# A change to a kernel

A Trainium2 kernel in raw Bass. Each change is traced through the code before it is run; then its result is given, and at the end why.

## The inputs

From the reference program:

~~~python
D_MODEL = 1024
BATCH = 1
SEQ = 512
DEPTH = 1
SB_HEADS = 8
SB_HEAD_DIM = 64
SB_WIDTH = SB_HEADS * SB_HEAD_DIM
SB_BLOCK = 128
POOL_WINDOWS = (2, 4, 8, 16)
POOL_GROUPS = 4
POOL_GROUP_DIM = 64
POOL_WIDTH = POOL_GROUPS * POOL_GROUP_DIM
GM_GROUPS = 4
GM_GROUP_DIM = 64
GM_WIDTH = GM_GROUPS * GM_GROUP_DIM
GM_CHUNK = 128
N_BRANCH = 3
D_FF = 4 * D_MODEL
RMS_EPS = 1e-6
IN_SIZES = (SB_WIDTH, SB_WIDTH, SB_WIDTH, POOL_WIDTH, GM_WIDTH, GM_WIDTH, N_BRANCH * D_MODEL)
D_IN = sum(IN_SIZES)
IN_SPLITS = tuple(int(s) for s in np.cumsum(IN_SIZES)[:-1])
GRID_W = 64
CTX_LEN = 256
N_MOD = 6
DIFF_HEADS = 4
DIFF_DH = 64
DIFF_VD = 2 * DIFF_DH
ATTN_WIDTH = DIFF_HEADS * DIFF_VD
HY_WIDTH = D_MODEL - ATTN_WIDTH
HY_ORDER = 2
HY_DIRS = 2
HY_EMB_DIM = 33
HY_BANDS = (HY_EMB_DIM - 1) // 2
HY_FILTER_ORDER = 64
HY_DECAY_TARGET = 1e-2
HY_FAST_DECAY_PCT = 0.3
HY_SLOW_DECAY_PCT = 1.5
Q_COLS = DIFF_HEADS * 2 * DIFF_DH
K_COLS = Q_COLS
V_COLS = ATTN_WIDTH
D_FF_2 = 2816
def setup_inputs(seed=0):
    out = dict(first_inputs(seed))
    for name, value in second_inputs(seed + 1).items():
        if name != "x":
            out[name + "_2"] = value
    return out
def setup_inputs(seed=0):
    import zlib
    import numpy as np
    out = dict(_drawn_inputs(seed))
    spreads = {}
    factors = {'gm_gain': 4.725,
     'b_spatial': 3.06,
     'ctx_2': 5.292,
     'c_ctx_2': 3.176,
     'b_mod_2': 7.126,
     'norm_mix_2': 8.0,
     'norm_ffn_2': 8.0,
     'lam_q1_2': 64.0,
     'lam_k1_2': 8.0,
     'lam_q2_2': 23.056,
     'lam_k2_2': 8.0,
     'subln_2': 40.313,
     'hy_conv_b_2': 43.025,
     'hy_b1_2': 3.642,
     'hy_b2_2': 2.741,
     'hy_freq_2': 8.0,
     'hy_norm_2': 39.978,
     'ffn_conv_b_2': 44.365,
     'final_norm_2': 2.799}
    for name, (base, spread) in spreads.items():
        noise = np.random.default_rng([zlib.crc32(name.encode()), seed]).standard_normal(out[name].shape)
        drawn = base * np.exp(spread * noise) if base else spread * noise
        out[name] = __import__('jax').numpy.asarray(drawn.astype(out[name].dtype))
    for name, factor in factors.items():
        out[name] = (out[name] * factor).astype(out[name].dtype)
    return out
~~~

## The kernel

This version passes the check below. Parts that the changes do not touch are left out, as marked.

~~~python
import numpy as np
import concourse.bass as bass
from concourse import mybir
from concourse.alu_op_type import AluOpType as ALU
from contextlib import ExitStack
F32 = mybir.dt.float32
F32R = mybir.dt.float32r
ACT = mybir.ActivationFunctionType
P = 128
S = 512
D = 1024
CHUNK = 2048
UNIT = 1024
SLOTS = 4
RAWS = 4
# ... lines 16 to 23 left out
def plan():
    out = []
    def pack(blocks, kind="w"):
        cur, n = [], 0
        for b in blocks:
            cur.append(b)
            n += b[3]
            if n == CHUNK:
                out.append((kind, cur))
                cur, n = [], 0
        if cur:
            out.append((kind, cur))
    def colmajor(name, c0, nm, kt=8):
        return [(name, k * P, c0 + m * P, P) for m in range(nm) for k in range(kt)]
    def wide(name, c0, n, ks, w=512):
        return [(name, k * P, c0 + j * w, w) for j in range(n) for k in ks]
    pack(colmajor("w_in", 1536, 4))
    pack(wide("w_in", 2048, 1, range(8), 256))
    pack(colmajor("w_in", 0, 8))
    pack(wide("w_in", 1024, 1, range(8)))
# ... lines 44 to 59 left out
    def with_spectrum(name, ks, order):
        pack(wide(name, 0, 2, ks))
        out.extend(("taps", [((order, e, k), 0, 0, 512) for k in range(4)]) for e in range(2))
    with_spectrum("w_out", range(8), 0)
    for hf in range(2):
# ... lines 65 to 71 left out
        if hf == 0:
            pack(wide("w_ff_out", 0, 2, range(16)))
            for i, ms in ((1, heavy), (4, heavy), (7, heavy), (9, light), (12, heavy)):
                out.insert(n0 + i, mod(ms.pop(0)))
        else:
            with_spectrum("w_ff_out", range(16, 32), 1)
# ... lines 78 to 81 left out
    pack(wide("w_in_2", 1024, 1, range(8)))
# ... lines 83 to 93 left out
    pack(wide("w_out_2", 0, 2, range(8)))
    for a, n in ((0, 12), (12, 10)):
        for m in range(a, a + n):
            pack([("ffn_w_up_2", k * P, o + m * P, P) for o in (0, 2816) for k in range(8)])
        pack(wide("ffn_w_down_2", 0, 2, range(a, a + n)))
# ... lines 99 to 133 left out
LOADS = list(RAW_AT)
# ... lines 135 to 138 left out
KT = range(8)
def unit(name, r, c, occ=0):
    return AT[name, r, c][occ][0]
class Waits:
    def __init__(self, engine, signal):
        self.engine, self.find, self.past = engine, signal, {}
    def wait_ge(self, name, n):
        s, before = self.find(name)
        if n > 0 and self.past.get(s.name, 0) < before + n:
            self.past[s.name] = before + n
            self.engine.wait_ge(s, before + n)
SHARED = {"sq": (("n1", 4), ("gm", 4), ("o", 8), ("nc", 2), ("nf", 8), ("s2", 16), ("n5", 4), ("o2", 8), ("dn", 9)),
          "sx": (("n2", 4), ("n3", 4)),
          "r": (("n1", 4), ("gm", 1), ("n2", 4), ("nc", 1), ("n3", 4), ("n5", 1)),
          "v": tuple((n, 8) for n in ("no", "nf", "n4", "nl")),
          "rt": (("n1", 4), ("gm", 1), ("no", 4), ("nc", 1), ("nf", 4), ("n5", 1), ("n4", 4), ("nl", 4)),
          "rx": (("n2", 4), ("n3", 4)),
          "xn": (("n1", 4), ("n2", 4), ("nc", 2), ("n3", 4), ("n5", 4), ("n4", 4)),
          "hi": (("n1", 8), ("n2", 8), ("nc", 2), ("n3", 8), ("n5", 4), ("n4", 16)),
          "lo": (("n1", 8), ("n2", 8), ("n3", 6), ("n5", 4), ("n4", 12)),
          "lp": (("nc", 2), ("n3", 2), ("n4", 4)),
          "zv": (("n3", 4), ("n4", 8)),
# ... lines 161 to 167 stand in the diff
          "p_score": (("p_sc", 24), ("p_ds", 16)),
          "p_weight": (("p_lk", 24), ("p_dt", 16)),
          "p_value": (("p_val", 24), ("p_dv", 16)),
          "p_narrow": (("p_ff", 32), ("p_up", 44)),
          "p_wide": (("p_o", 8), ("p_fo", 16), ("p_o2", 8), ("p_dn", 17)),
          "p_subn": (("p_sn", 4),),
          "high": (("qk_hi", 8), ("mx_hi", 4), ("ot_hi", 4), ("ef_hi", 4), ("g_hi", 12), ("ff_hi", 32), ("qk2_hi", 8),
                   ("ys_hi", 16), ("ug_hi", 22)),
          "low": (("qk_lo", 8), ("mx_lo", 4), ("ot_lo", 4), ("g_lo", 12), ("qk2_lo", 8)),
          "v_side": (("f_red", 21), ("tap_mul", 16), ("pg_pool", 4), ("gm_nv", 4), ("mx_z", 2)),
          "v_gate": (("eg_raw", 6), ("eg_mul", 4), ("ef_v", 8), ("g_mul", 18)),
# ... lines 179 to 182 left out
          "v_wide": (("o_y", 8), ("fo_y", 16), ("o2_v", 8), ("dn_v", 17)),
# ... lines 184 to 186 left out
          "a_first": (("proj_ev", 4), ("gmv_ev", 4), ("v_ev", 4), ("fo_c", 8)),
# ... lines 188 to 196 left out
BEFORE_IT.update({n: (kind, sum(k for _, k in names[:i]))
                  for kind, names in CHAINS.items() for i, (n, _) in enumerate(names)})
# ... lines 199 to 213 left out
def program(nc, a):
    ctx = ExitStack()
    with ctx:
        base = (nc.sbuf_base + 63) // 64 * 64
        names, sems, BANK = {}, {}, {}
        def at(name, kb, shape, dt=F32):
            names[name] = names.get(name, 0) + 1
            return nc.alloc_sbuf_tensor_at(f"{name}_{names[name]}", shape, dt, offset=base + int(kb * 1024))
        def signal(name):
            name, before = BEFORE_IT.get(name, (name, 0))
            if name not in sems:
                sems[name] = ctx.enter_context(nc.semaphore("s_" + name))
            return sems[name], before
        def sem(name):
            return signal(name)[0]
# ... lines 229 to 231 left out
        SPL = [at("spl", k, [P, 1280], F32R) for k in (10, 168)]
        WT = [at("wt", 3 * i, [P, 6, P]) for i in range(2)]
        HTh, HTl = at("HTh", 16, [P, 8, S], F32R), at("HTl", 32, [P, 8, S], F32R)
        TAB = [[at("tab", k, [P, 2, UNIT], F32R) for k in ks] for ks in ((128, 136), (32, 96))]
        RAW = [at("raw", 48 + 4 * i, [P, UNIT]) for i in range(RAWS)]
        WH = [at("wh", 64 + 4 * i, [P, UNIT], F32R) for i in range(SLOTS)]
        WL = [at("wl", 80 + 4 * i, [P, UNIT], F32R) for i in range(SLOTS)]
        FFh, FFl = at("FFh", 96, [P, 16, S], F32R), at("FFl", 128, [P, 16, S], F32R)
        QKh, QKl = at("QKh", 96, [P, 8, S], F32R), at("QKl", 112, [P, 8, S], F32R)
        MTh, MTl = QKh, QKl
        DELT, DEC = at("delt", 128, [P, CHUNK]), at("dec", 144, [P, CHUNK])
# ... lines 243 to 248 stand in the diff
        O2h, O2l = at("O2h", 128, [P, 4, S], F32R), at("O2l", 144, [P, 4, S], F32R)
        XO, SQO = at("xo", 136, [P, 4, S]), at("sqo", 128, [P, P])
        V2 = at("V2", 152, [P, 6, S])
        CS = at("cs", 152, [P, 2, S])
        EM = [[at("em", 164 + 3 * (2 * i + j), [P, 768]) for j in range(2)] for i in range(2)]
        U = at("U", 96, [P, 4, 1536])
        KF = [at("kf", 120 + 4 * i, [P, 2, S]) for i in range(2)]
        EDh, EDl = at("EDh", 152, [P, 4, S], F32R), at("EDl", 160, [P, 4, S], F32R)
        YS = [(at("ysh", k, [P, 2, S], F32R), at("ysl", k + 4, [P, 2, S], F32R)) for k in (0, 8, 168)]
        O3h, O3l = at("O3h", 152, [P, 4, S], F32R), at("O3l", 160, [P, 4, S], F32R)
        XN3, XN4 = at("xn3", 168, [P, 4, S]), at("xn4", 96, [P, 4, D])
# ... lines 260 to 271 left out
        SRT = at("smallring", 206.75, [P, 128])
        WPT = at("wpool", 207.25, [P, 2, 64])
        RD = at("rd", 207.25, [P, 32])
        PS = ctx.enter_context(nc.psum_tensor("PS", [P, 8, S], F32))
# ... lines 276 to 283 left out
        NF, N3, NC = SRT[:, 72:96], SRT[:, 0:16], SRT[:, 16:24]
        ND = [SRT[:, 96 + 8 * i:104 + 8 * i] for i in range(4)]
        N4, NL, N5 = SRT[:, 24:48], SRT[:, 48:72], SRT[:, 72:88]
        def T(k, n=S):
# ... lines 288 to 304 left out
        TAIL = {"w_out": unit("w_out", 0, S), "w_ff_out": unit("w_ff_out", 24 * P, S), "w_out_2": unit("w_out_2", 0, S),
# ... lines 306 to 346 left out
        def FO_OUT(hf, n, i):
            return 4 * n + i + 1 if hf == 0 else 8 + 2 * i + 1 if n else i + 1
        def tensor_program(engine):
# ... lines 350 to 354 left out
            turns = [tuple(range(8))]
            def bank(key, s, n, among=None):
                among = among or turns[0]
                i = place.get(among, -1) + 1
                place[among] = i
                b = among[i % len(among)]
                if drained[b] is not None:
                    e.wait_ge(drained[b][0], drained[b][1])
                drained[b] = (s, n)
                BANK[key] = b
                return b
# ... lines 366 to 375 left out
            def tp(out, in_):
                return nc.tensor.transpose(out, in_, IDENT)
            def weights(name, r, c, occ=0):
                u, o, n = AT[name, r, c][occ]
                if u != at_unit[0]:
                    assert u == at_unit[0] + 1
                    at_unit[0] = u
                    fresh[0] = u > 0
                    s, n_low = lows(u)
                    e.wait_ge(s, n_low)
                k = u % SLOTS
                return WH[k][:, o:o + n], WL[k][:, o:o + n]
# ... lines 388 to 404 left out
            def rehearse(n):
                for _ in range(n):
                    tp(PS[:, 7, 3 * P:4 * P], IDENT)
            e.wait_ge("ident", 1)
            rehearse(36)
            for i in range(4):
# ... lines 411 to 413 left out
                for k in KT:
                    if i == 0:
                        bank(("n1", k), "n1_lo", k + 1, tuple(range(8)))
                    m = tp(PS[:, BANK["n1", k], i * P:(i + 1) * P], Y[:, i, k * P:(k + 1) * P])
                    if i == 3:
                        m.then_inc(sem("p_n1"), 1)
            RING6, RING2 = tuple(range(6)), (6, 7)
            def first_group(key, s, n, c, done):
                b = bank(key, s, n, RING6)
# ... lines 423 to 433 left out
            def feature_group(key, s, n, c, ready, done):
                b = bank(key, s, n, RING6)
                for k in KT:
# ... lines 437 to 446 left out
            def first(k):
# ... lines 448 to 451 left out
                elif k < 12:
                    if k == 4:
                        for i in range(4):
                            bank(("gmv", i), "gmv_ev", i + 1, RING6)
                        for kk in KT:
# ... lines 457 to 459 left out
                else:
                    if k == 12:
                        for i in range(4):
                            bank(("v", i), "v_ev", V_TURN.index(i) + 1, RING6)
                    token_step("v", k - 12, 1024, S, "p_v", V_TURN)
            def filter_layer(l):
                b = bank(("filt", l), "f_red", 7 * l + 1, RING2)
# ... lines 467 to 473 left out
            def taps(i, o):
                n = 4 * i + 2 * o
                for d in range(2):
                    bank(("tap", n + d), "tap_mul", n + d + 1, RING2)
# ... lines 478 to 483 left out
            def mix(q):
                b = bank(("mix", q), *(("mx_lo", q + 1) if q < 2 else ("mx_z", q - 1)), RING2)
# ... lines 486 to 508 left out
            def scores(p):
                h, ss = SB[2 * p]
                c = h // 2
                for i in range(2):
                    bank(("z", 2 * p + i), "sb_e2", 2 * p + i + 1, ZB)
# ... lines 514 to 536 left out
            def values(p):
                h, ss = SB[2 * p]
                if ss[0] == 3:
                    bank(("o", h // 2), "ot_lo", h // 2 + 1, OB)
# ... lines 541 to 550 left out
            def early(f):
                g, part = divmod(f, 4)
                if part == 0:
                    bank(("eg", g), "eg_raw", g + 1, RING2)
# ... lines 555 to 577 left out
            for q in range(4):
                b = bank(("eb", q), "eg_mul", q + 1)
# ... lines 580 to 584 left out
            for m in range(EARLY):
                b = bank(("ef", m), "ef_v", 4 * m + 1)
# ... lines 587 to 590 left out
            for m in range(EARLY, 8):
                q = m - EARLY
                for g in range(3):
                    b = bank(("gate", q, g), "g_sig", 3 * q + g + 1)
                    for k in KT:
                        i = mm3(PS[:, b, :], weights("w_in", k * P, 2304 + g * D + m * P), HT(k), k == 0, k == 7)
                    i.then_inc(sem("p_gate"), 1)
                for g, (name, ks, o) in enumerate((("w_br_sb", 4, 0), ("w_br_pool", 2, 4), ("w_br_gm", 2, 6))):
                    b = bank(("branch", q, g), "g_mul", 3 * q + g + 1)
# ... lines 600 to 602 left out
            def wide(n, key, s, count, name, ks, x, done, ready=None, between=None):
                bs = [bank((key, 4 * n + i), s, count(i)) for i in range(4)]
                for j, k in enumerate(ks):
                    if between:
                        between(j)
                    wk = weights(name, k * P, n * S)
                    if ready:
                        e.wait_ge(*ready(j))
                    h, l = x(j)
                    for i in range(4):
                        m = mm3(PS[:, bs[i], :], (h[:, i * P:(i + 1) * P], l[:, i * P:(i + 1) * P]), wk, j == 0,
                                j == len(ks) - 1)
                        if j == len(ks) - 1:
                            m.then_inc(sem(done), 1)
            def rows(n, key, s, count, name, ks, x, done, ready=None, among=None, between=None, split=False):
# ... lines 618 to 620 left out
                def step(i, j, wk, part=0):
                    if j == 0:
                        bs.append(bank((key, 4 * n + i + part), s, count(i + part), among))
# ... lines 624 to 638 left out
                for i in range(4):
                    for part in parts(i):
                        for j in range(head, last + 1):
# ... lines 642 to 645 left out
                            if between:
                                between(i, j)
# ... lines 648 to 650 left out
            for n, half_of in ((0, wide), (1, rows)):
                half_of(n, "out", "o_sq", lambda i: 4 * n + i + 1, "w_out", KT, lambda k: tile(MTh, MTl, k), "p_o", mt_ready)
            def spectrum(o, part):
# ... lines 654 to 657 left out
                else:
                    among = tuple(BANK["out" if o == 0 else ("fo", 1), i] for i in range(1, 5))
                for k in range(4):
                    w = weights((o, part, k), 0, 0)
                    for f in range(2):
                        if k == 0:
                            bank(("spec", q, f, 0), "sp_d", 8 * o + 4 * part + 2 * f + 2, among)
                            bank(("spec", q, f, 1), "sp_q", 4 * o + 2 * part + f + 1, among)
# ... lines 666 to 670 left out
            def first_part(o):
                return tuple(BANK["spec", 2 * o, f, k] for f in range(2) for k in range(2))
            def others(o):
                return tuple(x for x in range(8) if x not in first_part(o))
# ... lines 675 to 678 left out
            def turn(key, kd, xn, ready, s, done, among=tuple(range(8))):
                for k in range(kd):
                    b = bank((key, k), *s(k), among)
                    for i in range(4):
                        e.wait_ge(ready, i + 1)
                        r = tp(PS[:, b, i * P:(i + 1) * P], xn[:, i, k * P:(k + 1) * P])
                    r.then_inc(sem(done), 1)
            spectrum(0, 0)
            turn("n2", 8, Y, "n2_xn", split_out("n2"), "p_n2", others(0))
            spectrum(0, 1)
            def FF(k):
                return tile(FFh, FFl, k)
            for hf in range(2):
                for m in range(16):
                    b = bank(("ff", hf, m), "ff_sq", 16 * hf + m + 1,
                             others(0) if hf == 0 and m < 4 else None)
                    for k in KT:
                        if hf == 0 and m == 0:
# ... lines 697 to 720 stand in the diff
            for m in range(4):
                b = bank(("q2", m), "rp_cp", m + 1, others(1) if m < 2 else None)
                for k in KT:
                    e.wait_ge(*LOW_DONE("n3", k))
                    i = mm3(PS[:, b, :], weights("w_in_2", k * P, m * P), HT(k), k == 0, k == 7)
                i.then_inc(sem("p_q2"), 1)
            for m in range(4):
                b0, b1 = bank(("kc", m), "kc_lo", m + 1), bank(("kx", m), "rp_cp", 4 + m + 1)
                for k in KT:
                    e.wait_ge("nc_lp", 2)
                    w = weights("w_in_2", k * P, S + m * P)
# ... lines 732 to 736 left out
            bs = [bank(("v2", i), *V2_READY(i)) for i in range(6)]
# ... lines 738 to 771 left out
            def diff_turn(n):
# ... lines 773 to 775 left out
                for k in range(6):
                    i = tp(flat[:, k * P:(k + 1) * P], EM[n % 2][0][:, k * P:(k + 1) * P])
# ... lines 778 to 788 left out
            def hyena_part(j, part):
                if part == 0:
                    bank(("hy", j), "hc_v", 6 * j + 6, RING2)
# ... lines 792 to 799 left out
            def hyena_group(j):
                bank(("hy", j), "hc_v", 6 * j + 6, GROUP_AT[j])
                for k in KT:
                    i = mm3(PS[:, BANK["hy", j], :], weights("w_in_2", k * P, 1536 + j * P), HT(k), k == 0, k == 7)
                i.then_inc(sem("p_hy"), 1)
            def hyena_turn(j):
                b = bank(("ht", j), *(("fu_v", 2 * j + 2) if j < 4 else ("u_ev", j - 3)), HT_AT.get(j, RING4))
                e.wait_ge("hc_v", 6 * j + 6)
                for i in range(4):
                    r = tp(PS[:, b, i * P:(i + 1) * P], T(HSLOT(j))[:, i * P:(i + 1) * P])
                r.then_inc(sem("p_ht"), 1)
            def sub_turn(h):
                b = bank(("sn", h), "o2_lo", h + 1, RING4)
                e.wait_ge("sn_x", 4 * h + 4)
                for i in range(4):
                    r = tp(PS[:, b, i * P:(i + 1) * P], XO[:, i, h * P:(h + 1) * P])
# ... lines 816 to 833 left out
            def first_forward():
                b = [bank(("fw", 0, c), "pr_v", 4, RING4) for c in range(2)]
# ... lines 836 to 849 left out
            def forward(o, f):
                n = 4 * o + f
                for c in range(2):
                    b = bank(("fw", n, c), "pr_v", 6 * n + 4, (6,) if (n, c) == (5, 1) else RING4)
# ... lines 854 to 858 left out
            def backward(o, f):
                n = 4 * o + f
                y = n % 3
                for c in range(2):
                    e.wait_ge("ys_lo", 2 * n + c + 1)
                    for q in range(2):
                        if f == 0:
                            a = 2 * c + q
                            bank(("acc", o, a), *(("ac_q", 2 * o + a - 1) if a > 1 else ("ac_v", 4 * o + 2 * a + 2)),
# ... lines 868 to 911 left out
            banks0 = [bank(("o2", i), "o2_v", i + 1, RING4) for i in range(4)]
            wide2(0, banks0, [(O2, c) for c in range(4)])
            turn("n5", 4, XN3, "n5_xn", split_out("n5"), "p_n5", ACC)
            wide2(0, banks0, [(O3, c) for c in range(4, 8)])
            def turn_n4(hf, tiles):
                for k in KT:
                    if k % 2 == 0 and tiles[0] == 2 * hf:
                        bank(("n4", hf, k // 2), *Z_HALF(k + 1, hf), RING4 if hf == 0 else tuple(BANK["o2", 4 + i] for i in range(4)))
                    for i in tiles:
                        e.wait_ge("n4_xn", i + 1)
                        c = 256 * (k % 2) + P * (i % 2)
                        m = tp(PS[:, BANK["n4", hf, k // 2], c:c + P], XN4[:, i, k * P:(k + 1) * P])
                    if k % 2 and tiles[-1] == 2 * hf + 1:
                        m.then_inc(sem("p_n4"), 1)
            rows(1, "o2", "o2_v", lambda i: 4 + i + 1, "w_out_2", KT, lambda c: tile(*(O2 if c < 4 else O3), c % 4), "p_o2",
                 among=tuple(BANK["n5", k] for k in range(4)), between=lambda i, j: turn_n4(0, (0, 1)) if (i, j) == (3, 1) else None)
            FIRST = [(m, q) for m in range(2) for q in range(2)]
            for m, q in FIRST:
                bank(("up", m, q), "uc_v", 7 * m + 6 + q, RING4)
            def up_early(m, q):
                c, out = HALF(0), PS[:, BANK["up", m, q], HALF(0)]
                for k in KT:
# ... lines 934 to 937 left out
                for k in KT:
# ... lines 939 to 946 left out
            for m, q in FIRST:
                c = HALF(1)
                for k in KT:
# ... lines 950 to 953 left out
            early_banks = tuple(BANK["up", m, q] for m, q in FIRST)
            turns[0] = tuple(x for x in range(8) if x not in early_banks) + early_banks
            for first_m, count in ((0, 12), (12, 10)):
                for m in range(first_m, first_m + count):
                    for q in range(2 if m > 1 else 0):
                        b = bank(("up", m, q), "uc_v", 7 * m + (6 if q == 0 else 7))
                        for k in KT:
                            i = mm3(PS[:, b, :], weights("ffn_w_up_2", k * P, 2816 * q + m * P), HT(k), k == 0, k == 7)
                        i.then_inc(sem("p_up"), 1)
                for n in range(2):
# ... lines 964 to 968 left out
                    else:
                        wide(*down)
        def scalar_program(engine):
# ... lines 972 to 974 left out
            def weights(upto):
                while done[0] <= min(upto, NU - 1):
                    u = done[0]
                    if u not in PRE:
                        i, n = RAW_AT["unit", u, 0], UNITS[u][2]
                        e.wait_ge(f"d_raw{i % RAWS}", 16 * (i // RAWS + 1))
                        if u >= SLOTS:
                            e.wait_ge("w_used", u - SLOTS + 1)
                        act(WH[u % SLOTS][:, :n], RAW[i % RAWS][:, :n], ACT.Copy).then_inc(sem("w_hi"), 1)
                    done[0] += 1
# ... lines 985 to 996 left out
            for k in KT:
                if k == 4:
                    weights(1)
                e.wait_ge("p_n1", k + 1)
                act(HTh[:, k, :], PS[:, BANK["n1", k], :], ACT.Copy, scale=pp("g_mix_pre", k)).then_inc(sem("n1_hi"), 1)
            def take_values(ts):
                for t in ts:
# ... lines 1004 to 1174 left out
            for k in KT:
                if k == 2:
                    weights(u + 2 * SLOTS - 1)
                e.wait_ge("p_n2", k + 1)
                act(HTh[:, k, :], PS[:, BANK["n2", k], :], ACT.Copy, scale=pp("g_ff_pre", k)).then_inc(sem("n2_hi"), 1)
            weights(unit((0, 1, 3), 0, 0) + SLOTS - 1)
            for hf in range(2):
                for m in range(16):
# ... lines 1183 to 1187 left out
                        e.wait_ge(f"d_kd{q}", 16)
                    act(T(q % 2), PS[:, BANK["ff", hf, m], :], ACT.Relu).then_inc(sem("ff_relu"), 1)
                    e.wait_ge("ff_sq", q + 1)
                    if hf:
                        e.wait_ge("p_fo", 8)
                    act(FFh[:, m, :], T(2 + q % 2), ACT.Copy).then_inc(sem("ff_hi"), 1)
                    if q == 0:
                        take_spectrum(0, 1)
                    if q == 28:
                        e.wait_ge("d_ct", 16)
                        for i in range(2):
# ... lines 1199 to 1204 stand in the diff
                    e.wait_ge("nf_sq", q - 1)
                    act(T(q % 2), half(Y, i, n), ACT.Square,
                        accum_out=NF[:, 2 * i + n:2 * i + n + 1]).then_inc(sem("nf_sq"), 1)
                if hf == 0:
                    for n in range(2):
                        weights(unit("w_ff_out", 15 * P, n * S) + SLOTS - 1)
                        for i in range(4):
                            e.wait_ge("p_fo", 4 * n + i + 1)
                            act(half(Y, i, n), PS[:, BANK[("fo", 0), 4 * n + i], :], ACT.Copy).then_inc(sem("fo_c"), 1)
            e.wait_ge("ax", 2)
# ... lines 1215 to 1222 stand in the diff
                square_fo(i, 0)
            u = TAIL["w_ff_out"]
            weights(u + SLOTS - 1)
            for i in range(0, 8, 4):
                e.wait_ge("w_used", u)
                act(HCh[:, i:i + 4, :], ZC[:, i:i + 4, :], ACT.Copy).then_inc(sem("nc_hi"), 1)
            for i in range(4):
                square_fo(i, 1)
                root(NF[:, 16 + i:17 + i], NF[:, 8 + i:9 + i], D, "nf_v", 2 * i + 1).then_inc(sem("nf_rt"), 1)
                if i >= 2:
                    weights(u + SLOTS + 2 * (i - 2))
# ... lines 1234 to 1239 left out
            def shifted(key, kd, w, slots, gain, shift, dh):
# ... lines 1241 to 1243 left out
                for k in range(kd):
                    if k % 2:
# ... lines 1246 to 1248 left out
                        act(T(slots[k % len(slots)], w), PS[:, BANK[key, k], :w], ACT.Identity, scale=gain[:, k:k + 1],
# ... lines 1250 to 1256 left out
            shifted("n3", 8, S, (5, 6, 7, 4), AX, MOD[:, 0:8], HTh)
# ... lines 1258 to 1286 left out
            for k in KT:
# ... lines 1288 to 1317 left out
            def conv_center(j):
# ... lines 1319 to 1322 left out
                act(T(HSLOT(j)), PS[:, BANK["hy", j], :], ACT.Identity, scale=pp("hy_conv_w_2", 12 + j),
# ... lines 1324 to 1424 left out
            for k in range(4):
                e.wait_ge("p_n5", k + 1)
                act(O3h[:, k, :], PS[:, BANK["n5", k], :], ACT.Copy, scale=pp("hy_norm_2", k)).then_inc(sem("n5_hi"), 1)
# ... lines 1428 to 1433 left out
            def shifted_half(hf):
# ... lines 1435 to 1438 left out
                for k in KT:
                    if k % 4 > 1:
                        e.wait_ge("p_n4", 4 * hf + k // 2 + 1)
                        if k >= 4:
                            e.wait_ge(*LOW_HALF(k - 4, hf))
                        act(T(4 + k % 4)[:, c], PS[:, BANK["n4", hf, k // 2], HALF(k % 2)], ACT.Identity,
# ... lines 1445 to 1466 left out
            for first_m, count in ((0, 12), (12, 10)):
                for m in range(first_m, first_m + count):
# ... lines 1469 to 1472 left out
                    act(z, PS[:, BANK["up", m, 0], :], ACT.Identity, scale=pp("ffn_conv_w_2", 22 + m),
# ... lines 1474 to 1504 left out
        def vector_program(engine):
            e = Waits(engine, signal)
            tt, ts, stt = nc.vector.tensor_tensor, nc.vector.tensor_scalar, nc.vector.scalar_tensor_tensor
# ... lines 1508 to 1522 left out
            def weights(upto):
                while low[0] <= min(upto, NU - 1):
                    u = low[0]
                    begun = summed[0] < len(MODS) and MODS[summed[0]][2] == u
                    if begun:
                        modulation(summed[0], 0)
                    if u not in POOL_LOW and u not in PRE:
                        n, k = UNITS[u][2], u % SLOTS
                        e.wait_ge("w_hi", highs(u))
                        tt(WL[k][:, :n], RAW[RAW_AT["unit", u, 0] % RAWS][:, :n], f32(WH[k][:, :n]),
                           ALU.subtract).then_inc(sem("lo_dve"), 1)
                    if begun:
                        modulation(summed[0], 1)
                        summed[0] += 1
                    low[0] += 1
            for i in range(4):
# ... lines 1539 to 1541 left out
                ts(Y[:, i, :], X[:, i, :], N1[:, 12 + i:13 + i], None, ALU.mult).then_inc(sem("n1_xn"), 1)
            e.wait_ge("d_c", 16)
            for k in KT:
                e.wait_ge("n1_hi", k + 1)
                stt(HTl[:, k, :], PS[:, BANK["n1", k], :], pp("g_mix_pre", k), f32(HTh[:, k, :]), ALU.mult,
# ... lines 1547 to 1563 left out
            def filter_layer(l):
# ... lines 1565 to 1567 left out
                ts(y, ps, pp(f"hy_b{l + 1}_2"), pp("hy_freq_2"), ALU.add, ALU.mult).then_inc(sem("f_red"), 1)
                e.wait_ge("f_red", 7 * l + 1)
                ts(n, y, 1.0 / (2.0 * np.pi), MAGIC, ALU.mult, ALU.add).then_inc(sem("f_red"), 1)
                e.wait_ge("f_red", 7 * l + 2)
                ts(n, n, MAGIC, None, ALU.subtract).then_inc(sem("f_red"), 1)
# ... lines 1573 to 1576 left out
                ts(y, y, 3.1415925, -3.1415925, ALU.min, ALU.max).then_inc(sem("f_red"), 1)
# ... lines 1578 to 1714 left out
            def scaled(key, r, i):
# ... lines 1716 to 1718 left out
                ts(Y[:, i, :], X[:, i, :], r[:, 12 + i:13 + i], None, ALU.mult).then_inc(sem(key + "_xn"), 1)
# ... lines 1720 to 1729 left out
            for i in range(4):
# ... lines 1731 to 1733 left out
                elif i:
                    scaled("n2", N2, i - 1)
# ... lines 1736 to 1741 left out
            for i in (2, 3):
                scaled("n2", N2, i)
# ... lines 1744 to 1758 left out
            for k in KT:
# ... lines 1760 to 1762 left out
                stt(HTl[:, k, :], PS[:, BANK["n2", k], :], pp("g_ff_pre", k), f32(HTh[:, k, :]), ALU.mult,
                    ALU.subtract).then_inc(sem("n2_lo"), 1)
            weights(unit((0, 1, 3), 0, 0) + SLOTS - 1)
            for hf in range(2):
                for m in range(16):
# ... lines 1768 to 1770 left out
                    e.wait_ge("ff_lo", q - 1)
                    if q < 2:
                        e.wait_ge(f"d_kd{2 + q}", 16)
                    stt(T(2 + q % 2), PS[:, BANK["ff", hf, m], :], 0.0, T(q % 2), ALU.max, ALU.mult).then_inc(sem("ff_sq"), 1)
                    if q == 0:
                        spectrum(0, 1)
                    if q == 28:
                        e.wait_ge("mod_acc", HEAVY_STEPS)
                        tt(MOD[:, 0:16], MOD[:, 0:16], pp("b_mod_2", 0, 16), ALU.add).then_inc(sem("mod_add"), 1)
                        tt(MODC[:, 0:16], MODC[:, 0:16], pp("b_mod_2", 0, 16), ALU.add).then_inc(sem("mod_add"), 1)
                        e.wait_ge("mod_add", 2)
# ... lines 1782 to 1789 stand in the diff
                e.wait_ge("p_fo", 8 + 4 * n + i + 1)
                e.wait_ge("fo_c", 8)
                tt(half(Y, i, n), PS[:, BANK[("fo", 1), 4 * n + i], :], half(Y, i, n), ALU.add).then_inc(sem("fo_y"), 1)
            def gain_ff(i, n):
# ... lines 1794 to 1799 stand in the diff
            for i in range(4):
                gain_ff(i, 0)
            u = TAIL["w_ff_out"]
            weights(u + SLOTS - 1)
            for i in range(4):
                out_ff(i, 1)
                if i == 3:
                    weights(u + SLOTS + 1)
                elif i:
                    scaled("n3", N3, i - 1)
                total(NF, i, "nf_v", "nf_sq")
                gain_ff(i, 1)
                factor(NF, i, "nf_v", "nf_rt")
                e.wait_ge("fo_y", 8 + 2 * i + 2)
# ... lines 1814 to 1816 left out
            for i in (2, 3):
                scaled("n3", N3, i)
            def shifted(key, kd, w, slots, gain, shift, dh, dl):
# ... lines 1820 to 1824 left out
                for k in range(kd):
                    if k % 2 == 0:
                        e.wait_ge("p_" + key, k + 1)
                        e.wait_ge("ax", 2 if key == "n3" else 3)
                        if k >= len(slots):
                            e.wait_ge(*LOW_DONE(key, k - len(slots)))
                        ts(T(slots[k % len(slots)], w), PS[:, BANK[key, k], :w], gain[:, k:k + 1], shift[:, k:k + 1],
                           ALU.mult, ALU.add).then_inc(sem(key + "_zv"), 1)
                    if key == "n3" and k == 2:
                        spectrum(1, 0, (1,))
                    if key == "n3" and k == 6:
# ... lines 1836 to 1841 left out
            shifted("n3", 8, S, (5, 6, 7, 4), AX, MOD[:, 0:8], HTh, HTl)
# ... lines 1843 to 1873 left out
            for k in KT:
# ... lines 1875 to 1877 left out
            for i in V2_TURN:
# ... lines 1879 to 1881 left out
                ts(V2[:, i, :], PS[:, BANK["v2", i], :], 2.0 ** -10, None, ALU.mult).then_inc(sem("v2_evv"), 1)
# ... lines 1883 to 1890 left out
            ts(LR[:, 2:4], LR[:, 2:4], 2.0 ** 118, None, ALU.min).then_inc(sem("lam_v"), 1)
# ... lines 1892 to 1894 left out
            ts(LAM, LAM, lam_init, None, ALU.subtract).then_inc(sem("lam_v"), 1)
            ts(SUBG, pp("subln_2"), 1.0 - lam_init, None, ALU.mult).then_inc(sem("lam_v"), 1)
# ... lines 1897 to 1921 left out
            def diff_weights(n):
# ... lines 1923 to 1928 left out
                ts(r[:, 4:5], r[:, 2:3], q[:, 1:2], LAM, ALU.mult, ALU.mult).then_inc(sem("df_r"), 1)
# ... lines 1930 to 1983 left out
            ts(sums, q, 2.0 ** 100, 0.0625, ALU.is_lt, ALU.mult).then_inc(sem("sub_v"), 1)
            ts(r, q, 2.0 ** 100, 2.0 ** 21, ALU.min, ALU.mult).then_inc(sem("sub_v"), 1)
# ... lines 1986 to 2022 left out
            for i in range(4):
                ts(XN3[:, i, :], U[:, i, 0:512], N5[:, 12 + i:13 + i], None, ALU.mult).then_inc(sem("n5_xn"), 1)
            weights(unit("w_out_2", 3 * P, 0) + SLOTS - 1)
            for k in range(4):
                e.wait_ge("n5_hi", k + 1)
                stt(O3l[:, k, :], PS[:, BANK["n5", k], :], pp("hy_norm_2", k), f32(O3h[:, k, :]), ALU.mult,
# ... lines 2029 to 2041 left out
            def shifted_half(hf):
# ... lines 2043 to 2048 left out
                for k in KT:
                    if k % 4 < 2:
                        e.wait_ge("p_n4", 4 * hf + k // 2 + 1)
# ... lines 2052 to 2054 left out
                        ts(T(4 + k % 4)[:, c], PS[:, BANK["n4", hf, k // 2], HALF(k % 2)], AFF[:, k:k + 1],
# ... lines 2056 to 2062 left out
            def scaled_n4(i):
                factor(N4, i, "n4_v", "n4_rt")
                ts(XN4[:, i, :], X[:, i, :], N4[:, 20 + i:21 + i], None, ALU.mult).then_inc(sem("n4_xn"), 1)
# ... lines 2066 to 2084 left out
            def last_tile():
# ... lines 2086 to 2088 left out
                for c in range(2):
                    cols, wide = slice(256 * c, 256 * c + 256), slice(S + 256 * c, S + 256 * c + 256)
                    e.wait_ge("p_dn", 16 + c)
                    tt(z[:, cols], PS[:, BANK[("dn", 12), 7 + c], 0:256], BC[0][:, wide], ALU.mult).then_inc(sem("dn_v"), 1)
# ... lines 2093 to 2095 left out
                    tt(y[:, wide], x[:, cols], g[:, wide], ALU.mult).then_inc(sem("fin_y"), 1)
# ... lines 2097 to 2105 left out
                ts(y[:, S:], y[:, S:], NL[:, 23:24], None, ALU.mult).then_inc(sem("fin"), 1)
# ... lines 2107 to 2142 left out
        def gpsimd_program(engine):
# ... lines 2144 to 2146 left out
            def weights(upto):
                while low[0] <= min(upto, NU - 1):
                    u = low[0]
                    if u in POOL_LOW:
                        n, k = UNITS[u][2], u % SLOTS
                        e.wait_ge("w_hi", highs(u))
                        tt(WL[k][:, :n], RAW[RAW_AT["unit", u, 0] % RAWS][:, :n], f32(WH[k][:, :n]),
                           ALU.subtract).then_inc(sem("lo_pool"), 1)
                    if u in PRE:
                        load_pre(u)
                    low[0] += 1
# ... lines 2158 to 2250 left out
            engine.dma_start(BC[0][:, :], a["silu"][1, :].partition_broadcast(P)).then_inc(sem("d_sx"), 16)
# ... lines 2252 to 2260 left out
            e.wait_ge("w_used", TAIL["w_ff_out"])
            load_tables(1, 1)
            for i in range(0, 8, 4):
                e.wait_ge("nc_hi", i // 4 + 1)
                tt(HCl[:, i:i + 4, :], ZC[:, i:i + 4, :], f32(HCh[:, i:i + 4, :]), ALU.subtract).then_inc(sem("nc_lp"), 1)
# ... lines 2266 to 2323 left out
        def sync_program(engine):
            e = Waits(engine, signal)
            loaded = [0]
            def load():
                n = loaded[0]
                kind, x, h = LOADS[n]
# ... lines 2330 to 2335 left out
                j, o, w = (MODS[x][0], h * UNIT, UNIT) if kind == "mod" else UNITS[x]
# ... lines 2337 to 2346 left out
            def weights(upto):
                while loaded[0] < len(LOADS):
                    kind, x, _ = LOADS[loaded[0] - RAWS]
                    if (x if kind == "unit" else MODS[x][2]) > upto:
                        return
                    load()
# ... lines 2353 to 2363 left out
            engine.dma_start(DELT[:, :], a["delt"].partition_broadcast(P)).then_inc(sem("d_w4"), 16)
            engine.dma_start(SKIP[:, :], a["hy_skip"].partition_broadcast(1)).then_inc(sem("d_w4"), 16)
            e.wait_ge("p_n1", 8)
# ... lines 2367 to 2369 left out
            for g in range(4):
                engine.dma_start(BB[64 * (g % 2):64 * (g % 2) + 64, g // 2, :],
                                 a["b_spatial"][g, :].partition_broadcast(64)).then_inc(sem("d_g"), 16)
            engine.dma_start(GMG, a["gm_gain"].partition_broadcast(P)).then_inc(sem("d_g"), 16)
# ... lines 2374 to 2392 left out
            e.wait_ge("d_silu", 16)
            engine.dma_start(SC[:, :], a["silu"][0, :].partition_broadcast(P)).then_inc(sem("d_sc"), 16)
            for m in range(EARLY, 8):
                if m == EARLY + 1:
                    e.wait_ge("ef_v", 8)
                    engine.dma_start(BC[0][:, :], a["g_mix_post"].partition_broadcast(P)).then_inc(sem("d_bc0"), 16)
                    engine.dma_start(BC[1][:, :], a["g_ff_post"].partition_broadcast(P)).then_inc(sem("d_bc1"), 16)
                    e.wait_ge("p_val", 24)
                    engine.dma_start(X[:, :, :], a["xc"].rearrange("(t p) d -> p t d", p=P)).then_inc(sem("d_xa"), 16)
                weights(unit("w_br_gm", 0, m * P) + SLOTS - 1)
            weights(unit("w_ff_in", 0, 24 * P))
# ... lines 2404 to 2410 stand in the diff
            weights(unit((1, 1, 3), 0, 0) + SLOTS - 1)
            e.wait_ge("mod_acc", MOD_STEPS[-1])
            engine.dma_start(LAMT[:, 0:256], a["lam"].partition_broadcast(P)).then_inc(sem("d_lam"), 16)
            e.wait_ge("mod_add", 3)
            for i, c in enumerate((40, 16)):
# ... lines 2416 to 2422 stand in the diff
            weights(unit("w_in_2", 0, 1536 + (AHEAD - 1) * P) + SLOTS - 1)
            def kd_done():
                for k in range(8):
                    e.wait_ge(f"d_kd{k}", 32)
            def load_spectrum(n):
                o, f = divmod(n, 4)
                if n >= 2:
                    e.wait_ge("pr_v", 6 * (n - 2) + 4)
                engine.dma_start(KF[n % 2][:, :, :], a["kd"][o, f]).then_inc(sem(f"d_kf{n % 2}"), 16)
            e.wait_ge("p_ds", 16)
            kd_done()
# ... lines 2434 to 2446 left out
            engine.dma_start(BC[1][:, :], a["final_norm"].partition_broadcast(P)).then_inc(sem("d_fn"), 16)
# ... lines 2448 to 2456 left out
        block = ctx.enter_context(nc.Block())
# ... lines 2458 to 2470 left out
def constants():
# ... lines 2472 to 2495 left out
    negt = -tl[taps].reshape(4, P).T
# ... lines 2497 to 2500 left out
    out["spec"] = halves(spec.reshape(2, 4, P, 256).transpose(2, 0, 1, 3).reshape(P, CHUNK))
# ... lines 2502 to 2513 left out
    out["pp"] = {"invw": invw, "negt": negt, "cnt": cnt.reshape(P, 32)}
    return out
def mod_features(m):
    at = np.arange(256)
# ... lines 2518 to 2521 left out
def kernel(**inputs):
# ... lines 2523 to 2526 left out
    def flat(n):
        return i[n].reshape(i[n].shape[1:]) if i[n].shape[0] == 1 else i[n]
    mats = {n: flat(n) for n in ("w_in", "w_br_sb", "w_br_pool", "w_br_gm", "w_out", "w_ff_in", "w_ff_out",
# ... lines 2530 to 2533 left out
    for j, (kind, blocks) in enumerate(chunks):
        if kind == "taps":
            continue
        if kind == "mod":
            w = mats["w_mod_2"][:, mod_features(blocks[0][2] // 256)].T.reshape(2, P, 8, P)
            ws[j] = w.transpose(1, 0, 3, 2).reshape(P, CHUNK)
            continue
        if kind == "pre":
# ... lines 2542 to 2544 left out
        at = 0
# ... lines 2546 to 2549 left out
    for n, k in PP_SIZES:
        o = PP[n][0]
        if n in c["pp"]:
            ppv[:, o:o + k] = c["pp"][n]
        elif n.startswith("hy_b") or n == "hy_freq_2":
            ppv[:, o] = np.tile(i[n].reshape(-1), 2)
        else:
            ppv[:, o:o + k] = i[n].reshape(k, P).T
    for first in GATES:
        o = PP["b_mod_2"][0] + 2 * first
        ppv[:, o:o + 8] = i["b_mod_2"].reshape(-1)[first * 256:first * 256 + D].reshape(P, 8)
    arrays = {
# ... lines 2562 to 2567 stand in the diff
        "gm_gain": i["gm_gain"][0], "g_mix_post": i["g_mix_post"][0], "g_ff_post": i["g_ff_post"][0],
        "final_norm": i["final_norm_2"], "hy_skip": i["hy_skip_2"].reshape(-1),
        "lam": np.concatenate([i[n].reshape(-1) for n in ("lam_q1_2", "lam_q2_2", "lam_k1_2", "lam_k2_2")]),
        "hy_w4_2": i["hy_w4_2"][0].reshape(64, 2, 2, S).transpose(2, 0, 1, 3).reshape(P, D),
    }
    for n in ("hy_w1_2", "hy_w2_2", "hy_w3_2"):
        arrays[n] = np.tile(i[n][0], (1, 2))
    arrays = {k: np.ascontiguousarray(v) for k, v in arrays.items()}
    nc = bacc.Bacc("TRN2", target_bir_lowering=False, num_devices=1)
    args = {k: nc.dram_tensor("in_" + k, list(v.shape), F32, kind="ExternalInput").ap() for k, v in arrays.items()}
    args["out"] = nc.dram_tensor("out", [S, D], F32, kind="ExternalOutput").ap()
    args["kd"] = nc.dram_tensor("kd", [2, 4, P, 2, S], F32, kind="Internal").ap()
# ... lines 2580 to 2585 stand in the diff
    got = r.results[0]["out"]
    return np.concatenate([got[:256], got[256:][::-1]], axis=0)[None]
~~~

## The check

Each version is built for the chip and then run in the instruction-level simulator with its race detector on. The run must end, and the outputs must be finite and agree with the reference within bounds. A version can fail by a data race, a semaphore race, a deadlock, NaN or inf, wrong values, a read of memory that it has not written, or a refusal by the build. The simulator fills memory that was never written with NaN and refuses most reads of bytes that still belong to an earlier tile.

## Change 1, to the kernel above

~~~diff
--- before.py
+++ after.py
@@ -161,7 +161,7 @@
           "za": (("nc", 8), ("n3", 4), ("n4", 8))}
 BEFORE_IT = {f"{n}_{kind}": (kind, sum(k for _, k in names[:i]))
              for kind, names in SHARED.items() for i, (n, _) in enumerate(names)}
-CHAINS = {"p_turn": (("p_n1", 8), ("p_n2", 8), ("p_nc", 4), ("p_n3", 8), ("p_n5", 4), ("p_n4", 8)),
+CHAINS = {"p_turn": (("p_n1", 8), ("p_n2", 8), ("p_n3", 8), ("p_n5", 4), ("p_n4", 8)),
           "p_first": (("p_proj", 4), ("p_gmv", 4), ("p_qk", 8), ("p_v", 4)),
           "p_side": (("p_filt", 3), ("p_tap", 16), ("p_mix", 4)),
           "p_early": (("p_eg", 6), ("p_eb", 4), ("p_ef", 2)),
@@ -243,6 +243,7 @@
         SKIP = at("skip", 152, [1, D])
         OTh, OTl = at("OTh", 128, [P, 8, S], F32R), at("OTl", 144, [P, 8, S], F32R)
         CT, ZC = at("ct", 184, [P, 2, D]), at("zc", 40, [P, 8, 256])
+        CF, CROW = at("cf", 184, [P, 8, 256]), at("crow", 192, [P, 256])
         HCh, HCl = at("HCh", 136, [P, 8, 256], F32R), at("HCl", 128, [P, 8, 256], F32R)
         KTh, KTl = at("KTh", 96, [P, 4, 768], F32R), at("KTl", 108, [P, 4, 768], F32R)
         QTh, QTl = at("QTh", 120, [P, 4, S], F32R), at("QTl", 144, [P, 4, S], F32R)
@@ -697,24 +698,12 @@
                             e.wait_ge("n2_lo", k + 1)
                         i = mm3(PS[:, b, :], weights("w_ff_in", k * P, (16 * hf + m) * P), HT(k), k == 0, k == 7)
                     i.then_inc(sem("p_ff"), 1)
-                def context(j):
-                    if j % 3 == 2 and j < 12:
-                        q = j // 3
-                        out = [BANK[("fo", 1), i] for i in range(4)]
-                        b = bank(("nc", q), "nc_za", 2 * q + 2, tuple(x for x in turns[0] if x not in out)[:2])
-                        for k in (2 * q, 2 * q + 1):
-                            for t in range(2):
-                                e.wait_ge("nc_xn", t + 1)
-                                c = (2 * (k % 2) + t) * P
-                                m = tp(PS[:, b, c:c + P], CT[:, t, k * P:(k + 1) * P])
-                        m.then_inc(sem("p_nc"), 1)
                 ffs = ("w_ff_out", range(16 * hf, 16 * hf + 16), FF, "p_fo", lambda k: ("ff_lo", 16 * hf + k + 1))
                 for n in range(2):
                     if hf and n:
                         rows(n, ("fo", hf), "fo_y", lambda i: FO_OUT(hf, n, i), *ffs)
                     else:
-                        wide(n, ("fo", hf), "fo_y" if hf else "fo_c", lambda i: FO_OUT(hf, n, i), *ffs,
-                             between=context if hf else None)
+                        wide(n, ("fo", hf), "fo_y" if hf else "fo_c", lambda i: FO_OUT(hf, n, i), *ffs)
             spectrum(1, 0)
             turn("n3", 8, Y, "n3_xn", shifted_out("n3"), "p_n3", others(1))
             spectrum(1, 1)
@@ -1199,6 +1188,13 @@
                             e.wait_ge("nc_sq", i)
                             act(BC[0][:, :], CT[:, i, :], ACT.Square, accum_out=NC[:, i:i + 1]).then_inc(sem("nc_sq"), 1)
                         root(NC[:, 4:6], NC[:, 0:2], D, "nc_sq", 2).then_inc(sem("nc_rt"), 1)
+                        engine.dma_start(CF[:, :, :], a["ctx_t"]).then_inc(sem("d_cf"), 16)
+                    if q == 29:
+                        e.wait_ge("nc_r", 1)
+                        engine.dma_start(a["crow"][0, :].rearrange("(p t) -> p t", p=P), NC[:, 6:8]).then_inc(sem("d_nc"), 16)
+                    if q == 30:
+                        e.wait_ge("d_nc", 16)
+                        engine.dma_start(CROW[:, :], a["crow"][0, :].partition_broadcast(P)).then_inc(sem("d_crow"), 16)
                 def square_fo(i, n):
                     q = 4 * n + i
                     e.wait_ge("fo_y", FO_OUT(1, n, i))
@@ -1215,8 +1211,8 @@
             for k in KT:
                 if k % 2 == 0:
                     weights(unit("w_ff_out", (18 + 3 * k // 2) * P, 0) + SLOTS - 1)
-                e.wait_ge("p_nc", k // 2 + 1)
-                act(ZC[:, k, :], PS[:, BANK["nc", k // 2], k % 2 * 256:k % 2 * 256 + 256], ACT.Identity,
+                e.wait_ge("nc_xn", k + 1)
+                act(ZC[:, k, :], CF[:, k, :], ACT.Identity,
                     scale=AC[:, k:k + 1], bias=MODC[:, k:k + 1]).then_inc(sem("nc_za"), 1)
             weights(unit("w_ff_out", 31 * P, 0) + SLOTS - 1)
             for i in range(4):
@@ -1782,8 +1778,6 @@
                         stt(AX, MOD[:, 8:16], 1.0, pp("norm_mix_2", 0, 8), ALU.add, ALU.mult).then_inc(sem("ax"), 1)
                         stt(AC, MODC[:, 8:16], 1.0, pp("norm_mix_2", 0, 8), ALU.add, ALU.mult).then_inc(sem("ax"), 1)
                         factor_of(NC, 2, "nc_r", "nc_rt")
-                        for i in range(2):
-                            ts(CT[:, i, :], CT[:, i, :], NC[:, 6 + i:7 + i], None, ALU.mult).then_inc(sem("nc_xn"), 1)
                 if hf == 0:
                     weights(unit("w_ff_out", 15 * P, S) + SLOTS - 1)
             def out_ff(i, n):
@@ -1794,6 +1788,11 @@
                 e.wait_ge("nf_sq", 4 * n + i + 1)
                 e.wait_ge("d_bc1", 16)
                 tt(half(Y, i, n), half(Y, i, n), BC[1][:, n * S:(n + 1) * S], ALU.mult).then_inc(sem("fo_y"), 1)
+            e.wait_ge("d_cf", 16)
+            e.wait_ge("d_crow", 16)
+            for k in KT:
+                weights(unit("w_ff_out", (16 + k) * P, 0) + SLOTS - 1)
+                tt(CF[:, k, :], CF[:, k, :], CROW[:, :], ALU.mult).then_inc(sem("nc_xn"), 1)
             weights(unit("w_ff_out", 31 * P, 0) + SLOTS - 1)
             for i in range(4):
                 out_ff(i, 0)
@@ -2404,7 +2403,7 @@
             for k in range(4, 8):
                 e.wait_ge(f"d_kd{k}", 16)
             e.wait_ge("mod_acc", HEAVY_STEPS)
-            engine.dma_start(CT[:, :, :], a["ctx"].rearrange("(t p) d -> p t d", p=P)).then_inc(sem("d_ct"), 16)
+            engine.dma_start(CT[:, :, :], a["ctx"].rearrange("(p t) d -> p t d", p=P)).then_inc(sem("d_ct"), 16)
             weights(unit((1, 0, 1), 0, 0) + SLOTS - 1)
             e.wait_ge("p_fo", 16)
             engine.dma_start(CS[:, :, :], a["rope"]).then_inc(sem("d_cs"), 16)
@@ -2416,7 +2415,7 @@
                 engine.dma_start(a["gates"][i, :].rearrange("(p k) -> p k", p=P), MOD[:, c:c + 8]).then_inc(sem("d_gate"), 16)
             weights(unit("w_in_2", 0, 1536) + SLOTS - 1)
             e.wait_ge("d_gate", 32)
-            e.wait_ge("nc_sq", 2)
+            e.wait_ge("nc_xn", 8)
             e.wait_ge("fo_y", 16)
             for i in range(2):
                 engine.dma_start(BC[i][:, :], a["gates"][i, :].partition_broadcast(P)).then_inc(sem(f"d_gate{i}"), 16)
@@ -2562,6 +2561,7 @@
         "ws": ws, "pp": ppv, "cst": c["cst"], "rope": c["rope"], "zt": c["zt"], "delt": c["delt"],
         "spec": c["spec"], "wd": np.stack(wd),
         "x": i["x"][0], "xc": i["x"][0][token_of_column()], "ctx": i["ctx_2"][0],
+        "ctx_t": i["ctx_2"][0].T.reshape(8, P, 256).transpose(1, 0, 2),
         "w_spatial": np.ascontiguousarray(i["w_spatial"][0].transpose(2, 0, 1)),
         "w_pool": np.ascontiguousarray(i["w_pool"][0].reshape(2, 2, 64, 64).transpose(1, 2, 0, 3).reshape(P, 2, 64)),
         "b_spatial": np.ascontiguousarray(np.tile(i["b_spatial"][0], (1, 4))),
@@ -2580,6 +2580,7 @@
     args["taps"] = nc.dram_tensor("taps", [2, 2, P, 4, S], F32, kind="Internal").ap()
     args["silu"] = nc.dram_tensor("silu", [2, D], F32, kind="Internal").ap()
     args["gates"] = nc.dram_tensor("gates", [2, D], F32, kind="Internal").ap()
+    args["crow"] = nc.dram_tensor("crow", [1, 256], F32, kind="Internal").ap()
     args["xs"] = nc.dram_tensor("xs", [S, D], F32, kind="Internal").ap()
     program(nc, args)
     r = run(nc, [{"in_" + k: v for k, v in arrays.items()}], core_ids=[0])
~~~

### Trace

1. The diff, in order.
   - `CHAINS["p_turn"]` loses `("p_nc", 4)`.
   - New SBUF names are `CF` (184 KiB, 8 KiB) and `CROW` (192 KiB, 1 KiB).
   - The PE's `context` transposes of `CT` go, with their banks, their `nc_xn` waits and `between=`.
   - ScalarE gains three DMAs: `ctx_t` to `CF` (`d_cf`), `NC[:, 6:8]` to `crow` (`d_nc`), and `crow` to `CROW` (`d_crow`).
   - The `ZC` activations read `CF` after `nc_xn` k+1.
   - VectorE loses two `CT` scalings (2 x `nc_xn`) and gains eight `CF` multiplies (8 x `nc_xn`).
   - The `CT` load becomes `"(p t) d"`. The sync gate loads wait `nc_xn` 8 instead of `nc_sq` 2.
   - The host array `ctx_t` and the DRAM tensor `crow` are added.

2. `p_turn` offsets. Old bases were n1 0, n2 8, nc 16, n3 20. Now n3 is 16, n5 24, n4 28. Four `p_nc` increments leave with the entry, so increments and waits move together. This is consistent.

3. Layout of the new data. `ctx.T` is [1024, 256]; `reshape(8,P,256).transpose(1,0,2)` gives [P, 8, 256], feature k*128+p, token along the row. `CT` now holds token 2p+t in partition p, so `NC[p, 6+t]` is the factor of token 2p+t, and `"(p t) -> p t"` stores it at address 2p+t in `crow`. `CROW` then has the factors in token order. Values are right, and the sum of squares per token is unchanged.

4. Does the `CF` DMA overwrite `CT` while it is read? Both occupy 184 to 192 KiB. The reads are the two Square activations, and `root(..., "nc_sq", 2)` stands before the DMA with that threshold as its argument, as in the old code. The other old readers (the scalings and transposes) are removed. For `crow`, `e.wait_ge("nc_r", 1)` precedes the store and `e.wait_ge("d_nc", 16)` precedes the load. Both DMAs are plain copies from ACT. VectorE waits for `d_cf` and `d_crow` at 16. The reads are covered.

5. `CROW` at 192 KiB: the owner of that address is in left-out lines. The changed sync wait for `nc_xn` 8 before loading `BC[i]` would cover a share with `BC[0]`, whose Square junk output precedes `nc_r`. Nothing printed contradicts it.

6. Did the removed block carry an ordering? Before, `rows` took banks drained by `nc_za`, so `w_used` implied the `ZC` writes were finished before `act(HCh..., ZC...)`. Is that ordering lost? Between the two now stand `square_fo(0..3, 0)`, each with `e.wait_ge("nf_sq", q - 1)`. At q=2 and q=3 these wait for completion of ScalarE instructions later than the last `ZC` write. ScalarE is strict FIFO by the Trainium skill's page on PSUM, so this suspicion closes. The bank rotation of `turns[0]` is also unaffected, because `context` used its own two-bank tuple as key.

7. Deadlock in the weights? VectorE at k calls for `unit((16+k)P)+3`. ScalarE at k=0 has made highs to `unit(18P)+3`, at k=2 to `unit(21P)+3`, at k=4 to `unit(24P)+3`, at k=6 to `unit(27P)+3`. VectorE needs 16, 17, 18, ..., 23. At k=4 ScalarE needs the unit of row 24 begun by the PE, and VectorE's k=2 call already covers lows through the unit of rows 24 and 25. No cycle appears.

8. Counts of `nc_xn`. The line `"xn": (("n1", 4), ("n2", 4), ("nc", 2), ("n3", 4), ("n5", 4), ("n4", 4))` is in `SHARED`, and no hunk edits it. `BEFORE_IT` gives bases n1 0, n2 4, nc 8, n3 10, n5 14, n4 18. The old code incremented nc twice: 8 to 10, as declared. The new loop `for k in KT: ... .then_inc(sem("nc_xn"), 1)` increments eight times: 8 to 16. ScalarE's waits are 9 to 16 and sync's is 16; both are met correctly. Does anything reset or rename the later users? No hunk does.

9. Consequence for n3. In `turn("n3", 8, Y, "n3_xn", ...)` the PE waits xn >= 11, 12, 13, 14. The semaphore already holds 16 after the `CF` loop, before `out_ff(0, 0)`. The real n3 increments carry it 17, 18, 19, 20. All four waits pass with no `scaled("n3", ...)` write finished. Could PE be held back otherwise by `spectrum(1, 0)`? Its weight lows might be issued by VectorE after some scalings, but the deciding lines 654 to 657 and 1814 to 1816 are left out. So n3 is suspect rather than proved from these lines alone.

10. n5. Base 14, waits 15 to 18; the value on entry is 20. `tp(..., XN3[:, i, ...])` is therefore unguarded by its semaphore against `ts(XN3[:, i, :], ...)`, which raises xn from 20 to 24. Only incidental orderings from weights and banks remain.

11. n4. Base 18, waits `n4_xn` 1 to 4 are 19 to 22; the value before any `XN4` write is 24. The real writes raise it to 25, 26, 27, 28. `turn_n4(0, (0, 1))` runs inside `rows` at (i, j) = (3, 1), when PE has just issued row 2 and part of row 3. `XN4` tile 1 depends on VectorE post-processing of row 1, including a root on ScalarE, and the printed wait that tied PE to it, `e.wait_ge("n4_xn", i + 1)`, is now vacuous. Tiles 2 and 3 depend on the rows just produced, through gain, squares, factor and `ts(XN4[:, i, :], X...)`. PE may read them in the second transposes before VectorE writes them. Across three users (n3, n5, n4) every guard is void.

12. Which class? All xn increments come from VectorE in program order, so no increments compete, and the thresholds are merely too low. The buffers hold older finite data (`Y`, and `U`'s range for `XN4`), so NaN is less natural. An unordered PE read against a VectorE write of the same SBUF bytes is what a race detector meets first; wrong values would follow.

13. Forecast: the context rewrite itself is sound, but six surplus increments on the shared `xn` semaphore let PE transpose `Y`, `XN3` and `XN4` before their scalings are written. A data race is expected. The small doubt is that hidden waits order all three.

Verdict before the run: it fails with a data race (chance of passing: 3 in 100).

### Result

The version failed with a data race.

~~~text
RaceCondition: Single-core race (core 0)
WRITE(Y_1_122) without proper synchronization with prior op READ(Y_1_122) which is PE instruction #3467, but this WRITE is only synchronized with PE instructions through #3439.
Prior Instruction I-4033 :  PE Matmult wait:S[s_xn]>=14 out=[dt.float32@PS_set+1920:[[4096, 128], [1, 128]]] in=[dt.float32@cst_1_129_set:[[512, 128], [1, 128]], dt.float32@Y_1_122_set+3072:[[4096, 128], [1, 128]]] start_tensor_calc=True stop_tensor_calc=True is_transpose=True tile_size=(128, 128) tile_position=(0, 0)  update:S[s_p_turn]++1
Current Instruction I-8916 : ACT Activation wait:S[s_v_x]>=8 out=[dt.float32@Y_1_122_set+3072:[[4096, 128], [1, 1024]], dt.float32@smallring_1_135_set+3:[[128, 128], [1, 1]]] in=[dt.float32@X_1_49_set+3072:[[4096, 128], [1, 1024]], 0, 1, 0] func=ActivationFunctionType.Square  update:S[s_n3_sq]++1
~~~

## Trying a fix

Steps 8 and 9 found it: `S[s_xn]>=14` is `n3_xn` 4 on stale base 10. PE's I-4033 transposes tile 3 of `Y` (`+3072`) before ACT's I-8916, its `n3_sq` Square, writes it. `("nc", 8)` moves the bases of `n3`, `n5` and `n4` together.

~~~diff
--- before.py
+++ after.py
@@ -154,5 +154,5 @@
           "rt": (("n1", 4), ("gm", 1), ("no", 4), ("nc", 1), ("nf", 4), ("n5", 1), ("n4", 4), ("nl", 4)),
           "rx": (("n2", 4), ("n3", 4)),
-          "xn": (("n1", 4), ("n2", 4), ("nc", 2), ("n3", 4), ("n5", 4), ("n4", 4)),
+          "xn": (("n1", 4), ("n2", 4), ("nc", 8), ("n3", 4), ("n5", 4), ("n4", 4)),
           "hi": (("n1", 8), ("n2", 8), ("nc", 2), ("n3", 8), ("n5", 4), ("n4", 16)),
           "lo": (("n1", 8), ("n2", 8), ("n3", 6), ("n5", 4), ("n4", 12)),
~~~

The bases become n3 16, n5 20 and n4 24, so the `n3` waits are 17 to 20 and only the real scalings satisfy them. No buffer, bank or instruction moves. The `ZC` writes over part of `HTl` still follow the `ff` evacuations. A second fault could lie in the unprinted owner of `CROW`'s bytes or in the weight pacing around the new loop, but the printed waits there look sufficient. Chance of passing: 88 in 100.

The patched version passed the check.

The run confirms that the declared count was the fault and that the context rewrite passes with it; the patched version was not run on a chip. The patch cures the fault: each transpose waits again for its own scaling. It gives up no part of the change. One entry moves three bases, so no other place needs mending; `n5` and `n4` passed with it but were never tested alone.

## Why change 1 failed

The deciding rule comes from the code: `BEFORE_IT` sums the counts declared in `SHARED`, so each entry that has another after it must equal the increments its stage makes, or the users after it wait on a wrong base.

Before the change nc incremented twice, as declared. The last n3 wait was then reached only by `scaled("n3", N3, 3)`, which follows the tile's Square through its sum; the lines that form the sum are left out.

A chip would be harmed: engines order only through semaphores, by the Trainium skill's architecture page, and PE can transpose `Y` before its scaling. No chip run is shown.

The trace in hindsight. Steps 8 and 9 decided it. The recounts of steps 10 and 11 hold as well.

Step 12 is false in the pair: "an unordered PE read against a VectorE write" is what "a race detector meets first". The message names an ACT Square write of `Y` against the PE read; that Square stands in left-out lines.

Step 9 left n3 open because of left-out weight lines; the message settles that nothing hidden orders its tile 3. The n5 and n4 exposures of steps 10 and 11 were not run separately; the patched version has neither, since the same entry moves their bases. Step 5 rested on left-out lines, and the patched version passed with that layout.

To carry over. When a change alters how many times a stage increments a semaphore shared through a table of declared counts, compare the increments made with the table entry, then recompute the waits of every later user of that semaphore.
